# A change to a kernel

A Trainium2 kernel in Tile. Each change is traced through the code before it is run; then its result is given, and at the end why.

## The inputs

From the reference program:

~~~python
D_MODEL = 1024
BATCH = 1
SEQ = 256
DEPTH = 2
GRID_W = 64
CTX_LEN = 256
HEAD_DIM = 64
ATTN_SCALE = HEAD_DIM ** -0.5
CONV_A_CH = D_MODEL // 2
CONV_A_WIDTH = 31
CONV_B_CH = D_MODEL // 2
CONV_B_WIDTH = 3
CONV_SPLITS = [CONV_A_CH, 2 * CONV_A_CH, 2 * CONV_A_CH + CONV_B_CH, 2 * CONV_A_CH + 2 * CONV_B_CH]
CONV_IN_COLS = 2 * CONV_A_CH + 3 * CONV_B_CH
CONV_OUT_ROWS = CONV_A_CH + CONV_B_CH
GQA_Q_HEADS = (D_MODEL // 2) // HEAD_DIM
GQA_KV_HEADS = GQA_Q_HEADS // 4
NA_HEADS = (D_MODEL // 2) // HEAD_DIM
NA_WIN_ROWS = 8
NA_WIN_COLS = 16
Q_BLOCK = 128
ROPE_THETA = 10000.0
ROPE_AXIS_DIM = HEAD_DIM // 2
Q_COLS_C = GQA_Q_HEADS * HEAD_DIM
KV_COLS_C = GQA_KV_HEADS * HEAD_DIM
COLS_D = NA_HEADS * HEAD_DIM
ATTN_SPLITS = [Q_COLS_C, Q_COLS_C + KV_COLS_C, Q_COLS_C + 2 * KV_COLS_C,
               Q_COLS_C + 2 * KV_COLS_C + COLS_D, Q_COLS_C + 2 * KV_COLS_C + 2 * COLS_D]
ATTN_IN_COLS = Q_COLS_C + 2 * KV_COLS_C + 3 * COLS_D
N_GROUPS = 4
DEPTH_2 = 1
def setup_inputs(seed=0):
    out = dict(first_inputs(seed))
    for name, value in second_inputs(seed + 1).items():
        if name != "x":
            out[name + "_2"] = value
    return out
def setup_inputs(seed=0):
    import zlib
    import numpy as np
    out = dict(_drawn_inputs(seed))
    spreads = {}
    factors = {'ctx': 5.836,
     'ada_b': 4.859,
     'conv_a_dw_b': 8.0,
     'conv_a_ln_g': 8.0,
     'conv_a_ln_b': 8.0,
     'q_norm_g': 8.0,
     'k_norm_g': 8.0,
     'na_rel_bias': 8.0,
     'router_b1': 8.0,
     'router_b2': 8.0,
     'b_mod_2': 5.639,
     'norm1_g_2': 6.861,
     'ssm_a_re_2': 64.0,
     'ssm_a_im_2': 64.0,
     'ssm_log_dt_2': 64.0,
     'ssm_b_re_2': 64.0,
     'ssm_b_im_2': 64.0,
     'ssm_c_re_2': 64.0,
     'ssm_c_im_2': 64.0,
     'b_ssm_glu_2': 47.168,
     'kv_norm_g_2': 8.0,
     'idx_k_norm_g_2': 8.0,
     'norm2_g_2': 3.901}
    for name, (base, spread) in spreads.items():
        noise = np.random.default_rng([zlib.crc32(name.encode()), seed]).standard_normal(out[name].shape)
        drawn = base * np.exp(spread * noise) if base else spread * noise
        out[name] = jnp.asarray(drawn.astype(out[name].dtype))
    for name, factor in factors.items():
        out[name] = (out[name] * factor).astype(out[name].dtype)
    return out
~~~

## The kernel

This version passes the check below. Parts that the changes do not touch are left out, as marked.

~~~python
from collections import deque
from contextlib import ExitStack
import numpy as np
import concourse.bass as bass
import concourse.tile as tile
from concourse import mybir
F32 = mybir.dt.float32
F32R = mybir.dt.float32r
I32 = mybir.dt.int32
U32 = mybir.dt.uint32
AF = mybir.ActivationFunctionType
OP = mybir.AluOpType
AX = mybir.AxisListType
PSUM = bass.MemoryType.PSUM
DRAM = bass.MemoryType.DRAM
P = 128
D = 1024
S = 256
NE = 32
SLOTS = 64
ALPHA = 4.0 ** 0.25
BIG = 1.0e30
# ... lines 23 to 28 stand in the diff
PACE = ((2, 3), (1, 1))
def constants():
    n = np.arange(P)
    parts = {}
    parts["ident"] = np.eye(P)
    parts["upper"] = (n[:, None] < n[None, :]).astype(np.float64)
    parts["flip8"] = np.kron(np.eye(2), np.eye(64)[::-1]) * 8.0
    parts["cond"] = (n[:, None] % 32 == np.arange(3)[None, :]).astype(np.float64)
    parts["part"] = n[:, None].astype(np.float64)
    parts["iota"] = np.broadcast_to(np.arange(64)[None, :], (P, 64))
    inv = (np.float32(10000.0) ** (-np.arange(0, 32, 2, dtype=np.float32) / np.float32(32))).astype(np.float32)
    t = np.arange(S)
    ar = (t // 64).astype(np.float32)[:, None] * inv
    ac = (t % 64).astype(np.float32)[:, None] * inv
    cos = np.stack([np.cos(ar), np.cos(ac)], 1).reshape(2, P, 32)
    sin = np.stack([np.sin(ar), np.sin(ac)], 1).reshape(2, P, 32)
    parts["cos"] = cos.transpose(1, 0, 2).reshape(P, 64)
    parts["sin"] = sin.transpose(1, 0, 2).reshape(P, 64)
    q = np.arange(64)
    cs = np.clip(q - 8, 0, 48)
    win = ((q[None, :] >= cs[:, None]) & (q[None, :] < cs[:, None] + 16)).astype(np.float64)
    win = np.concatenate([win[::-1], win[::-1]], 0)
    parts["wneg"] = (win - 1.0) * BIG
    qp = np.arange(S).reshape(2, P).T
    causal = (np.arange(S)[None, None, :] > qp[:, :, None]) * -BIG
    parts["causal"] = np.concatenate([causal[:, 0, 0:P], causal[:, 1]], 1)
    parts["pair"] = ((n[None, :] // 16) % 2 == n[:, None] // 64).astype(np.float64)
    attn = {k: parts.pop(k) for k in ("flip8", "cos", "sin", "wneg")}
    late = {k: parts.pop(k) for k in ("causal", "pair")}
    def pack(parts):
        offs, o = {}, 0
        for k, v in parts.items():
            offs[k] = (o, v.shape[1])
            o += v.shape[1]
        return np.ascontiguousarray(np.concatenate(list(parts.values()), 1).astype(np.float32)), offs
    return pack(parts), pack(attn), pack(late)
(CONST, COFF), (ATTN, AOFF), (LATE, LOFF) = constants()
CONSTS = {"const": CONST, "attnc": ATTN, "late": LATE}
class Kernel:
    def __init__(self, ctx, tc, I, out, dbg=None):
        self.tc, self.nc, self.I, self.out, self.dbg = tc, tc.nc, I, out, dbg or {}
        self.ctx = ctx
        nc = tc.nc
        self.cp = ctx.enter_context(tc.tile_pool(name="const", bufs=1))
# ... lines 73 to 79 stand in the diff
        self.bg = []
        self.fillers = deque()
        self.held = None
# ... lines 83 to 89 stand in the diff
            return w.rearrange("(k p) n -> p k n", p=P)[:, :, c0:c0 + n]
        def mod(w, sec, halves=(0, 1)):
            for s in sec:
                for h in halves:
                    st.append(("mod", pk(w, s * D + h * 512, 512)))
        ada = [I["ada_w"][0], I["ada_w"][1]]
        wm = I["w_mod_2"][0]
        mod(ada[0], [0, 1])
        cw = I["conv_w_in"][0]
        for s, m in ((1, []), (0, []), (3, [2]), (4, [3]), (2, [4])):
            st.append(("conv", pk(cw, s * 512, 512)))
            mod(ada[0], m)
        st.append(("convo", kp(I["conv_w_out"][0], 0, 512)))
        mod(ada[0], [5], [0])
        st.append(("convo", kp(I["conv_w_out"][0], 512, 512)))
        mod(ada[0], [5], [1])
        mod(ada[1], [0])
        def experts(l):
            for e in range(NE):
                st.append(("gate", I["expert_w_gate"][l][e].rearrange("(p k) n -> p k n", p=P)))
                st.append(("up", I["expert_w_up"][l][e].rearrange("(p k) n -> p k n", p=P)))
                st.append(("down", I["expert_w_down"][l][e].rearrange("(p k) n -> p k n", p=P)))
# ... lines 112 to 117 stand in the diff
        for c0, n, m in ((512, 256, ()), (0, 512, ((2, 0), (2, 1), (3, 0))), (1280, 512, ((3, 1),)), (1792, 512, ()),
                         (768, 512, ())):
            st.append(("attn", pk(aw, c0, n)))
            for sec, h in m:
                mod(ada[1], [sec], [h])
        mod(ada[1], [4])
        for h in range(2):
            st.append(("attno", kp(I["attn_w_out"][0], h * 512, 512)))
        mod(ada[1], [5])
        experts(1)
        mod(wm, [0, 1])
        w2 = I["w_in_2"][0]
        st.append(("in2", pk(w2, 0, 512)))
        st += [("space", F32)] * 3
        for c0, n in ((1024, 452), (512, 512)):
            st.append(("in2", pk(w2, c0, n)))
        for s, c0 in ((2, 1476), (3, 2500)):
            for h in range(2):
                mod(wm, [s], [h])
                st.append(("in2", pk(w2, c0 + h * 512, 512)))
        mod(wm, [4])
        wg = I["w_ssm_glu_2"][0]
        for c0 in (1024, 1536, 0, 512):
            st.append(("glu", kp(wg, c0, 512)))
        st.append(("space", F32R))
        for h in range(2):
            st.append(("proj", kp(I["w_attn_proj_2"][0], h * 512, 512)))
        for h in range(2):
            st.append(("out2", kp(I["w_out_2"][0], h * 512, 512)))
        mod(wm, [5])
        for j in range(6):
            n = 512 if j < 5 else 256
            st.append(("ffg", pk(I["w_ffn_gate_2"][0], j * 512, n)))
            st.append(("ffu", pk(I["w_ffn_up_2"][0], j * 512, n)))
            wd = I["w_ffn_down_2"][0]
            st.append(("ffd", wd[j * 512:j * 512 + n, :].rearrange("(k p) n -> p k n", p=P)))
        self.st = st
        self.st_loaded = {}
        self.st_next = 0
# ... lines 157 to 168 stand in the diff
                l, j = ap
                v = self.gather_expert(t, kind, self.ext[l][:, j:j + 1])
# ... lines 171 to 177 stand in the diff
        w = self.I["expert_w_" + kind].rearrange("l e (p k) n -> (l e p) (k n)", p=P)
        self.nc.gpsimd.indirect_dma_start(out=t, out_offset=None, in_=w,
                                          in_offset=bass.IndirectOffsetOnAxis(ap=idx, axis=0))
        return t.rearrange("p (k n) -> p k n", k=4 if kind == "down" else 8)
    def w(self, kind):
        i = self.st_next
        assert self.st[i][0] == kind, (self.st[i][0], kind)
# ... lines 185 to 191 stand in the diff
        while len(self.queue) > LEAD:
            self.pop()
    def pop(self):
        pe, got = self.queue.popleft()
        pe(got)
        self.step()
    def step(self):
        due = [f for n, f in self.deferred if n <= 1]
        self.deferred = [(n - 1, f) for n, f in self.deferred if n > 1]
        for f in due:
            f()
        self.tick()
    def after(self, n, f):
        self.deferred.append((n, f))
    def flush(self):
        while self.queue:
            self.pop()
        while self.deferred:
            self.step()
    def tick(self):
        for g in list(self.bg):
            if next(g, self) is self:
                self.bg.remove(g)
    def slowly(self, g, first, n):
        for _ in range(first):
            yield
        for _ in g:
            for _ in range(n):
                yield
    def paced(self, g, n, m):
        i = 0
        for _ in g:
            yield
            i += 1
            if i % n == 0:
                for _ in range(m - n):
                    yield
    def drain_bg(self):
        while self.bg:
            self.tick()
    def split(self, w):
        a, b = w.shape[1], w.shape[2]
        H = self.hl.tile([P, 1024], F32R, tag="H", name="H")[:, 0:a * b].rearrange("p (a b) -> p a b", a=a)
        L = self.hl.tile([P, 1024], F32R, tag="L", name="L")[:, 0:a * b].rearrange("p (a b) -> p a b", a=a)
        self.act(H, w, AF.Copy)
        self.tt(L, w, H.bitcast(F32), OP.subtract)
        return H, L
    def parts(self, hi, lo, x):
        self.act(hi, x, AF.Copy)
        self.tt(lo, x, hi.bitcast(F32), OP.subtract)
    def features(self, w, c0, n, xh, xl, T, post, bank=None, num=None):
        nk = w.shape[1]
        def pe(HL):
            H, L = HL
            for b in range((n + P - 1) // P):
# ... lines 247 to 257 left out
    def tokens(self, w, num, xh, xl, tiles, post, accs=None, first=True, last=True):
        nk, n = w.shape[1], w.shape[2]
        st = accs if accs is not None else {}
# ... lines 261 to 324 left out
    def setup(self):
        nc, I, cp = self.nc, self.I, self.cp
# ... lines 327 to 336 left out
        for i, n in enumerate(("x", "ctx")):
            nc.sync.dma_start(self.x[:, 2 * i:2 * i + 2], I[n][0].rearrange("(t p) d -> p t d", p=P))
        self.st_fill()
# ... lines 340 to 355 left out
        nc, I, cp = self.nc, self.I, self.cp
# ... lines 357 to 376 left out
    def modsec(self, m, s):
        box = {}
        def pe(w, num, h, k):
# ... lines 380 to 384 left out
            if k == 4:
# ... lines 386 to 391 left out
                self.held.append(end) if self.held is not None else end()
# ... lines 393 to 401 left out
        self.held = []
# ... lines 403 to 406 left out
        self.held = None
    def next_filler(self):
        while self.fillers:
# ... lines 410 to 412 left out
            self.fillers.popleft()
    def fill(self, n):
        ready = deque()
        for i in range(n + LEAD):
            p = self.next_filler() if i < n else None
            if p:
                ready.append((p[1], p[0]() if p[0] else None))
            if ready and (i >= LEAD or i >= n):
                pe, got = ready.popleft()
# ... lines 422 to 445 left out
    def get(self, pool, d, tag, bufs=1):
        t = pool.tile([P, D], F32, tag=tag, bufs=bufs, name=tag)
        self.nc.gpsimd.dma_start(t, d.partition_broadcast(P))
        return t
    def row(self, pool, col, tag, bufs=1):
        return self.get(pool, self.put(col), tag, bufs)
    def bcast_half(self, out, col):
        pd = self.pd()
        for k in range(4):
            self.mm(pd[:, k * P:(k + 1) * P], col[:, k:k + 1].to_broadcast([P, P]), self.c("ident"), True, True)
        self.copy(out, pd.rearrange("m (k p) -> m k p", k=4))
    def load_bcast(self, pool, ap, tag, n=D):
        t = pool.tile([P, n], F32, tag=tag, name=tag)
        self.nc.gpsimd.dma_start(t, ap.partition_broadcast(P))
        return t
    def norm(self, pool, x, out):
        nc = self.nc
        st = pool.tile([P, 2, 6], F32, tag="bn", bufs=2, name="bn")
        mv = pool.tile([P, 2], F32, tag="mv", bufs=2, name="mv")
        for h in range(2):
            nc.vector.bn_stats(st[:, h], x[:, h * 512:(h + 1) * 512])
        nc.vector.bn_aggr(mv, st)
        r = self.rsqrt(pool, mv[:, 1:2], 1, 1.0, 1e-5, "ln")
        self.stt(mv[:, 0:1], mv[:, 0:1], -1.0, r, OP.mult, OP.mult)
        self.act(out, x, AF.Identity, scale=r, bias=mv[:, 0:1])
    def fold(self, pool, l, i, m, s_sc, s_sh, n, tag):
        G = pool.tile([P, 2, 2, 8], F32, tag=tag, bufs=1, name=tag)
        g, b = self.lncol[:, i, l], self.lncol[:, i + 1, l]
        for j in range(n):
            self.tt(G[:, 0, j], g, self.modc[:, m, s_sc, :, j], OP.mult)
            self.tt(G[:, 1, j], b, self.modc[:, m, s_sc, :, j], OP.mult)
            self.tt(G[:, 1, j], G[:, 1, j], self.modc[:, m, s_sh, :, j], OP.add)
        return G
    def transposed(self, x, T, k, nk=8):
        pt = self.pt()
        for t in range(T):
            self.tr(pt[:, t * P:(t + 1) * P], x[:, t].rearrange("t (p k) -> t k p", k=nk)[:, k])
        return pt
    def affine(self, out, a, G, k, T, o=0, vector=0):
        for j in range((T + 1) // 2):
            cs = slice(j * S, (j + 1) * S)
            g, b = G[:, 0, j, k:k + 1], G[:, 1, j, k:k + 1]
            if (k + j + o) % 2 and not vector:
                self.act(out[:, cs], a[:, cs], AF.Identity, scale=g, bias=b)
            else:
                self.ts(out[:, cs], a[:, cs], g, OP.mult, b, OP.add)
    def prepare(self, pool, src, T, G, xh, xl, also=(), vector=0):
        v = {}
        for k in range(10):
            if k < 8:
                v[k] = pool.tile([P, T * P], F32, tag="v", bufs=3, name="v")
                self.affine(v[k], src(k), G, k, T, vector=vector)
            if k in also:
                also[k]()
            if 1 <= k < 9:
                self.act(xh[:, k - 1], v[k - 1], AF.Copy)
            if k > 1:
                self.tt(xl[:, k - 2], v.pop(k - 2), xh[:, k - 2].bitcast(F32), OP.subtract)
# ... lines 504 to 509 stand in the diff
            nc.gpsimd.memset(ones, 1.0 / 512)
            xh = pool.tile([P, 8, 512], F32R, name="xh")
            xl = pool.tile([P, 8, 512], F32R, name="xl")
            ya = pool.tile([P, 4, 512], F32, name="ya")
            tmp = pool.tile([P, 4, 2, S], F32, name="tmp")
            es2 = ExitStack()
            cin = es2.enter_context(tc.tile_pool(name="cin", bufs=1))
            dwr = cin.tile([31, 512], F32, name="dwr")
            nc.gpsimd.dma_start(dwr, I["conv_a_dw_w"][0])
            raw = lambda k: (ya[:, k] if k < 4 else tmp[:, k - 4].rearrange("p s t -> p (s t)"))
            for k in range(8):
                self.copy(raw(k), self.transposed(x, 4, k))
            self.mods(0, (0, 1))
            turn = self.setup2()
            dw = cin.tile([P, 4, 31], F32, name="dw")
            ypad = cin.tile([P, 4, 2, S + 30], F32, name="ypad")
            bpad = cin.tile([P, 2, 2, S + 2], F32, name="bpad")
            nc.gpsimd.memset(ypad, 0.0)
            nc.gpsimd.memset(bpad, 0.0)
            self.flush()
            G = pool.tile([P, 2, 2, 8], F32, name="G")
            for j in range(2):
                nc.vector.tensor_copy(G[:, 0, j], self.modc[:, 0, 1, :, j])
                nc.vector.tensor_copy(G[:, 1, j], self.modc[:, 0, 0, :, j])
            def section(f):
                w, num = self.w("conv")
                def post(c, a):
                    self.after(2, lambda: f(c, a.rearrange("p (s t) -> p s t", s=2)))
                return lambda c: self.features(w, c * P, P, xh, xl, 512, post, None, num if c == 3 else None)
            def view(t, c):
                return t[:, c].rearrange("p (s t) -> p s t", s=2)
            ready = {0, 1}
            def taps(c):
                dg = cin.tile([P, TAPS, P], F32, tag="dg", bufs=1, name="dg")
                for j in range(TAPS):
                    self.act(dg[:, j], self.c("ident"), AF.Copy, scale=dw[:, c, j:j + 1])
                def products(_):
                    a = self.pd()
                    for j in range(TAPS):
                        self.mm(view(a.unsqueeze(1), 0), dg[:, j], ypad[:, c, :, j:j + S], j == 0, j == TAPS - 1)
                    def out():
                        self.act(ya[:, c], a, AF.Identity, bias=self.rcol("conv_a_dw_b", c))
                        ready.add(c)
                    self.after(2, out)
                self.push(None, products)
            def dwconv():
                n = 0
                for c in range(4):
                    v = view(ya, c)
                    while c not in ready:
                        yield
                    if c < 2:
                        self.ts(v, ypad[:, c, :, 0:S], dw[:, c, 0:1], OP.mult, self.rcol("conv_a_dw_b", c), OP.add)
                    for j in range(1 if c < 2 else TAPS, 31):
                        self.stt(v, ypad[:, c, :, j:j + S], dw[:, c, j:j + 1], v, OP.mult, OP.add)
# ... lines 565 to 578 left out
            def value(c, a):
                self.tt(ypad[:, c, :, 15:15 + S], a, tmp[:, c], OP.mult)
                if c == 0:
                    self.bg.append(dwconv())
# ... lines 583 to 606 left out
            mix = es.enter_context(tc.tile_pool(name="mix", bufs=1))
            g1 = [self.row(mix, self.modc[:, 0, 2, :, i], f"g1{i}") for i in range(2)]
            w, num = self.w("convo")
            self.fillers.append(self.modsec(0, 5))
# ... lines 611 to 634 left out
            while self.queue:
                self.pop()
            self.folded(0)
            post = self.mixed(mix, x, 4, 0, g1)
            self.tokens(w[:, 0:4], num, xh, xl, range(4), post(0), accs, False, True)
            w, num = self.w("convo")
            self.tokens(w, num, xh, xl, range(4), post(1))
            while self.queue:
                self.pop()
            self.fillers.append(self.modsec(1, 0))
            self.fill(4)
            self.flush()
    def mixed(self, pool, x, T, l, g1):
        st = pool.tile([P, T, 2, 6], F32, name="bn")
        mv = pool.tile([P, T, 2], F32, name="mv")
        def half(h):
            def post(t, a):
                cs = slice(h * 512, (h + 1) * 512)
                u = pool.tile([P, 512], F32, tag="mo", bufs=2, name="mo")
                self.tt(u, a, g1[t // 2][:, cs], OP.mult)
                if l == 0:
                    self.stt(x[:, t, cs], x[:, t, cs], ALPHA, u, OP.mult, OP.add)
                else:
                    self.tt(x[:, t, cs], x[:, t, cs], u, OP.add)
                self.nc.vector.bn_stats(st[:, t, h], x[:, t, cs])
                if h == 1:
                    self.nc.vector.bn_aggr(mv[:, t], st[:, t])
                    if t == T - 1:
                        self.normed(pool, mv, T, lambda t: x[:, t])
            return post
        return half
    def normed(self, pool, mv, T, src):
        r = self.rsqrt(pool, mv[:, :, 1], T, 1.0, 1e-5, "ln")
        self.stt(mv[:, :, 0], mv[:, :, 0], -1.0, r, OP.mult, OP.mult)
        for t in range(T):
            if t % 2:
                self.act(self.x[:, t], src(t), AF.Identity, scale=r[:, t:t + 1], bias=mv[:, t, 0:1])
            else:
                self.ts(self.x[:, t], src(t), r[:, t:t + 1], OP.mult, mv[:, t, 0:1], OP.add)
    def folded(self, l):
        n = 2 - l
        self.hG = self.fold(self.small, l, 0, l, 4, 3, n, "hG")
    def mixer_out(self, yh, yl, x, T, l, kind):
        with self.tc.tile_pool(name="mix", bufs=1) as pool:
            g1 = [self.row(pool, self.modc[:, l, 2, :, i], f"g1{i}") for i in range(T // 2)]
            self.folded(l)
            post = self.mixed(pool, x, T, l, g1)
            for h in range(2):
                w, num = self.w(kind)
                self.tokens(w, num, yh, yl, range(T), post(h))
            self.flush()
            self.fill(2)
    def moe(self, l, T):
        nc, I, tc = self.nc, self.I, self.tc
        x = self.x
        rt = {}
        es_rw = ExitStack()
        rp = es_rw.enter_context(tc.tile_pool(name="rw", bufs=1, side="right"))
        self.rw = rp.tile([P, 8, 36], F32, name="rw")
# ... lines 694 to 699 stand in the diff
                      cnt=mp.tile([P, NE], F32, name="cnt"), rest=mp.tile([P, NE], F32, name="rest"),
                      nb=mp.tile([P, 1], I32, name="nb"), px=mp.tile([P, T, 2], F32, name="px"),
                      gx=mp.tile([P, T, 2], F32, name="gx"),
                      wts=mp.tile([P, 2, T], F32, name="wts"), pr=mp.tile([P, 2, T], F32, name="pr"),
                      fi=mp.tile([P, 2, T], F32, name="fi"))
            self.ext[l] = mp.tile([P, 2], I32, name="rows")
            self.res = self.x[:, 2:4].rearrange("p t d -> p (t d)").rearrange("p (k n) -> p k n", k=8) if l else \
                mp.tile([P, 8, T * P], F32, name="res")
            with tc.tile_pool(name="route", bufs=1) as rp:
                self.route(rp, l, T, x, hhl, rt)
            es_rw.close()
            with ExitStack() as es2:
                ep = es2.enter_context(tc.tile_pool(name="exp", bufs=1))
                self.experts(ep, l, T, hhl, rt)
            with ExitStack() as es2:
                ep = es2.enter_context(tc.tile_pool(name="over", bufs=1))
                rv = nc.values_load(rt["nb"][0:1, 0:1], min_val=0, max_val=2 * T,
                                    skip_runtime_bounds_check_because="a count of blocks")
                with tc.If(rv > 0):
                    self.overflow(ep, l, T, rv, hhl, rt)
            (self.combine if l else self.combine0)(T)
    def combine0(self, T):
        nc, x = self.nc, self.x
        with self.tc.tile_pool(name="comb", bufs=1) as cp:
            st = cp.tile([P, T, 2, 6], F32, name="bn")
            mv = cp.tile([P, T, 2], F32, name="mv")
            for t in range(T):
                xv = x[:, t].rearrange("t (p k) -> t k p", k=8)
                for u in range(2):
                    a = self.acc()
                    for k in range(4):
                        self.tr(a[:, k * P:(k + 1) * P], self.res[:, 4 * u + k, t * P:(t + 1) * P])
                    nc.vector.bn_stats(st[:, t, u], a)
                    self.act(xv[:, 4 * u:4 * u + 4], a.rearrange("t (k p) -> t k p", k=4), AF.Copy)
                nc.vector.bn_aggr(mv[:, t], st[:, t])
            self.normed(cp, mv, T, lambda t: x[:, t])
    def combine(self, T):
        nc = self.nc
        h = self.x[:, 2:4]
        with self.tc.tile_pool(name="comb", bufs=1) as cp:
            st = cp.tile([P, T, 2, 6], F32, name="bn")
            mv = cp.tile([P, T, 2], F32, name="mv")
            rows = cp.tile([P, 2, 8, P], F32, name="rows")
            v = [[self.acc() for _ in range(2)] for t in range(T)]
            for t in range(T):
                for u in range(2):
                    for k in range(4):
                        self.tr(v[t][u][:, k * P:(k + 1) * P], self.res[:, 4 * u + k, t * P:(t + 1) * P])
                    nc.vector.bn_stats(st[:, t, u], v[t][u])
                nc.vector.bn_aggr(mv[:, t], st[:, t])
            for i in range(2):
                for u in range(2):
                    ks = slice(4 * u, 4 * u + 4)
                    pt = self.pt()
                    for k in range(4 * u, 4 * u + 4):
# ... lines 755 to 795 left out
    def route(self, rp, l, T, x, hhl, rt):
        nc, I = self.nc, self.I
# ... lines 798 to 813 left out
        def back(t):
            for u in range(2):
# ... lines 816 to 821 left out
                los.append((hhl[:, t, 1, ks], v, hhl[:, t, 0, ks].bitcast(F32)))
        back(0)
        for _ in range(2):
            self.tt(*los.pop(0), OP.subtract)
# ... lines 826 to 918 left out
    def experts(self, ep, l, T, hhl, rt):
# ... lines 920 to 927 left out
        st = {}
# ... lines 929 to 1044 left out
        self.bg.append(self.slowly(self.blocks(ep, l, T, rt), 20, 1))
        if l:
            self.bg.append(self.slowly(self.ssm_tables(), 30, 3))
        turn, rest, adds = None, [], []
        for e in range(NB):
# ... lines 1050 to 1052 left out
            more = q + 1 < nq
            for i, p in enumerate(hidden(e, now)):
# ... lines 1055 to 1057 left out
                if adds:
                    self.push(*adds.pop(0))
            while adds:
                self.push(*adds.pop(0))
# ... lines 1062 to 1067 left out
            if j == 1 and more:
                job(onehot, q + 1)
            if j >= 2 and more:
# ... lines 1071 to 1080 left out
        self.fillers.extend(self.modsec(2, s) for s in (0, 1, 5)) if l else \
            self.fillers.extend(self.modsec(1, s) for s in range(1, 6))
# ... lines 1083 to 1088 left out
        while self.queue:
            self.pop()
# ... lines 1091 to 1095 left out
        self.drain_bg()
    def overflow(self, ep, l, T, rv, hhl, rt):
        nc, tc, x = self.nc, self.tc, self.x
        g = ep.tile([64, 512], F32, name="g")
        sg = ep.tile([64, 512], F32, name="sg")
        y = ep.tile([64, D], F32, name="y")
        e = ep.tile([P, 1], F32, name="e")
        rows = ep.tile([P, 1], I32, name="rows")
        px = ep.tile([P, T], F32, name="px")
        gt = ep.tile([P, T], F32, name="gt")
        OH = ep.tile([P, T, SLOTS], F32R, name="OH")
        xs = ep.tile([P, 8, SLOTS], F32, name="xs")
        hT = ep.tile([P, 4, SLOTS], F32, name="hT")
        oT = ep.tile([64, T * P], F32, name="oT")
        og = ep.tile([P, 64], F32, name="og")
        w = ep.tile([P, 4096], F32, name="w")
        def prod(lhs, w, n, cs):
            a = self.acc()[0:64]
            for k in range(n):
                self.mm(a, lhs[:, k], w[:, k, cs], k == 0, k == n - 1)
            return a
        with tc.For_i(0, rv, 1):
            oh, _ = self.pick(ep, l, T, rt, e, rows, px)
            self.gates(ep, T, rt, oh, gt)
            for t in range(T):
                self.ts(OH[:, t], self.c("iota"), px[:, t:t + 1], OP.is_equal)
            for k in range(8):
                pd = self.pd()
                for i in range(2):
                    for t in range(T):
                        self.mm(pd[:, 0:64], hhl[:, t, i, k], OH[:, t], i + t == 0, i == 1 and t == T - 1)
                self.copy(xs[:, k], pd[:, 0:64])
            full = slice(0, 512)
            self.act(sg, prod(xs, self.gather_expert(w, "gate", rows), 8, full), AF.Silu)
            self.tt(g, prod(xs, self.gather_expert(w, "up", rows), 8, full), sg, OP.mult)
            pt = self.pt()
            for j in range(4):
                self.tr(pt[:, j * 64:(j + 1) * 64], g.rearrange("s (p k) -> s k p", k=4)[:, j])
            self.act(hT, pt[:, 0:256].rearrange("p (k s) -> p k s", k=4), AF.Copy)
            wd = self.gather_expert(w, "down", rows)
            for h in range(2):
                cs = slice(h * 512, (h + 1) * 512)
                nc.vector.tensor_copy(y[:, cs], prod(hT, wd, 4, cs))
            yv = y.rearrange("s (p k) -> s k p", k=8)
            pt = self.pt()
            for t in range(T):
                self.ts(og, OH[:, t].bitcast(F32), gt[:, t:t + 1], OP.mult)
                self.tr(pt[0:64, t * P:(t + 1) * P], og)
            nc.vector.tensor_copy(oT, pt[0:64, 0:T * P])
            for k in range(8):
                a = self.acc()[:, 0:T * P]
                self.mm(a, yv[:, k], oT, True, True)
                for i in range(T // 2):
                    r = self.res[:, k, i * S:(i + 1) * S]
                    self.stt(r, a[:, i * S:(i + 1) * S], self.modc[:, l, 5, k:k + 1, i], r, OP.mult, OP.add)
    def attn(self):
# ... lines 1152 to 1157 stand in the diff
            qT = pool.tile([P, 4, S], F32, name="qT")
            kT = pool.tile([P, 512], F32, name="kT")
            vc = pool.tile([P, 4, P], F32, name="vc")
            qdT = pool.tile([P, 4, S], F32, name="qdT")
            kdT = pool.tile([P, 4, 512], F32, name="kdT")
            vd = pool.tile([P, 4, 512], F32, name="vd")
            ag = pool.tile([P, 2, 8], F32, name="ag")
            def residual():
                for i in range(2):
                    self.ts(ag[:, i], self.lncol[:, 2 + i, 0], ALPHA, OP.mult)
                    nc.gpsimd.dma_start(x[:, 2 + i], self.put(ag[:, i]).partition_broadcast(P))
                yield
                for i, op in enumerate((OP.mult, OP.add)):
                    for t in range(2):
                        self.tt(x[:, t], x[:, t], x[:, 2 + i], op)
                        yield
            with tc.tile_pool(name="attni", bufs=1) as ip:
                self.attn_in(ip, x, qT, kT, vc, qdT, kdT, vd, self.slowly(residual(), 1, 8))
            op = es.enter_context(tc.tile_pool(name="attno", bufs=1))
            oh = op.tile([P, 8, S], F32R, name="oh")
            ol = op.tile([P, 8, S], F32R, name="ol")
            self.drain_bg()
            with tc.tile_pool(name="attnh", bufs=1) as hp:
                self.heads(hp, x, qT, kT, vc, qdT, kdT, vd, oh, ol)
            self.fill(4)
            self.flush()
            self.mixer_out(oh, ol, x, 2, 1, "attno")
    def attn_in(self, pool, x, qT, kT, vc, qdT, kdT, vd, residual):
        nc, I = self.nc, self.I
        qg = self.load_bcast(pool, I["q_norm_g"][0], "qg", 64)
        kg = self.load_bcast(pool, I["k_norm_g"][0], "kg", 64)
        xh = pool.tile([P, 8, 512], F32R, name="xh")
        xl = pool.tile([P, 8, 512], F32R, name="xl")
        G = self.fold(pool, 0, 2, 1, 1, 0, 2, "G")
        wk, wq = self.w("attn"), self.w("attn")
        self.prepare(pool, lambda k: self.transposed(x, 4, k), 4, G, xh, xl,
                     {k: lambda: self.fill(1) for k in (4, 5, 6, 7, 8, 9)})
        self.bg.append(residual)
        ks = pool.tile([P, 4, 2, 64], F32, name="ks")
        qs = pool.tile([P, 2, 8, 64], F32, name="qs")
        def rms_rope(v, nt, n, g):
            m = nt * n
            f = v.rearrange("p t h d -> p (t h) d")
            W = pool.tile([P, 16, 64], F32, tag="W", name="W")[:, 0:m]
            self.act(W, f, AF.Square)
            yield
            ss = pool.tile([P, 16], F32, tag="ss", name="ss")[:, 0:m]
            nc.vector.tensor_reduce(out=ss, in_=W, axis=AX.X, op=OP.add)
            r = self.rsqrt(pool, ss, m, 1.0 / 64, 1e-6, f"rr{n}")
            yield
            self.tt(f, f, r.unsqueeze(2).to_broadcast([P, m, 64]), OP.mult)
            self.tt(f, f, g.unsqueeze(1).to_broadcast([P, m, 64]), OP.mult)
            yield
            W = W.rearrange("p (t h) d -> p t h d", h=n)
            for a in range(2):
                tm = pool.tile([P, 2, 8, 16], F32, tag="tm", name="tm")[:, :, 0:n]
# ... lines 1214 to 1244 left out
        def chain():
            yield from keys()
            yield
            while not done:
# ... lines 1249 to 1251 left out
        def post_kv(t, a):
            self.act(ks[:, t], a[:, 0:P].rearrange("p (h d) -> p h d", d=64), AF.Copy)
            self.copy(vc[:, t], a[:, P:2 * P])
            if t == 3:
                self.bg.append(chain())
        def post_q(t, a):
            self.act(qs[:, t].rearrange("p (i a) d -> p a i d", a=2), a.rearrange("p (a i d) -> p a i d", a=2, d=64),
                     AF.Copy)
            if t == 1:
                done.append(1)
# ... lines 1262 to 1276 left out
    def heads(self, hp, x, qT, kT, vc, qdT, kdT, vd, oh, ol):
        nc, I = self.nc, self.I
# ... lines 1279 to 1291 left out
        def head(h, na):
# ... lines 1293 to 1303 left out
            def scores():
# ... lines 1305 to 1307 left out
                for t in range(2):
# ... lines 1309 to 1313 left out
                    ss.append(s)
                self.ts(m, m, -0.125, OP.mult)
                for t in range(2):
# ... lines 1317 to 1319 left out
                    ps.append(p)
# ... lines 1321 to 1360 left out
    def second(self):
        nc, I, tc = self.nc, self.I, self.tc
        h = self.x[:, 2:4]
        with ExitStack() as es:
            pool = es.enter_context(tc.tile_pool(name="sec", bufs=1))
# ... lines 1366 to 1370 left out
            with ExitStack() as es2:
                q1 = es2.enter_context(tc.tile_pool(name="sec1", bufs=1))
                uh = q1.tile([P, 8, S], F32R, name="uh")
                ul = q1.tile([P, 8, S], F32R, name="ul")
                with tc.tile_pool(name="rm", bufs=1) as rp:
                    self.rms_mod(rp, h, uh, ul, 0, 1, 0)
                mp = es2.enter_context(tc.tile_pool(name="mid", bufs=1))
                ga, gb, nums = self.middle(mp, uh, ul, yh, yl, ath, atl)
                self.es_ssm.close()
                gp = es2.enter_context(tc.tile_pool(name="glu", bufs=1))
                g1 = self.row(gp, self.modc[:, 2, 2, :, 0], "g1")
                def blocks(kind, xh, xl, n, f):
                    for hh in range(2):
                        w, num = self.w(kind)
# ... lines 1385 to 1402 left out
                while self.queue:
                    self.pop()
                self.drain_bg()
                space, n5 = self.w("space")
                mh, ml = (space[:, i * 2048:(i + 1) * 2048].rearrange("p (j t) -> p j t", j=8) for i in range(2))
# ... lines 1408 to 1417 left out
                self.done(*nums, n5)
        self.dump("h1", h)
        with ExitStack() as es:
            pool = es.enter_context(tc.tile_pool(name="ffn", bufs=1))
# ... lines 1422 to 1437 left out
            for j in range(6):
# ... lines 1439 to 1442 left out
                hl_ = pool.tile([P, 4, S], F32R, tag="hl", bufs=2, name="hl")
# ... lines 1444 to 1466 left out
                o = pool.tile([P, D], F32, tag="of", bufs=2, name="of")
# ... lines 1468 to 1470 left out
        nc, I, sp = self.nc, self.I, self.sp
# ... lines 1472 to 1489 left out
        are, aim = self.rowt[:, oa:oa + N], self.rowt[:, ob:ob + N]
# ... lines 1491 to 1598 left out
    def ssm(self, mp, space, xsT, yh, yl):
# ... lines 1600 to 1602 left out
        Vs = [space[:, i * 1024:(i + 1) * 1024].rearrange("p (c i t) -> p c i t", c=2, i=2) for i in range(4)]
# ... lines 1604 to 1610 left out
        def inner(half, jj):
            bu = []
            r0 = 32 * jj
            for i in range(2):
# ... lines 1615 to 1619 left out
                bu.append(pa.rearrange("p (c f t) -> p c f t", c=2, t=P))
# ... lines 1621 to 1686 left out
    def middle(self, mp, uh, ul, yh, yl, ath, atl):
        nc, I = self.nc, self.I
# ... lines 1689 to 1699 left out
        (space1, num1), (space2, num2), (space3, num3) = (self.w("space") for _ in range(3))
# ... lines 1701 to 1713 left out
        def post_xs(c, a):
            self.copy(xsT[:, c], a[:, 0:S])
            if c == 3:
                scan.append(self.paced(self.ssm(mp, space1, xsT, yh, yl), *PACE[0]))
# ... lines 1718 to 1744 left out
        def start():
            ready.append(1)
            if len(ready) == 2:
                self.bg.append(self.paced(self.dsa(mp, cz, uk, uv, qiT, ckT, kiT, wi, qT, kT, V, mask, ath, atl),
# ... lines 1749 to 1771 left out
        while self.queue:
            self.pop()
        while scan[0] in self.bg:
# ... lines 1775 to 1814 left out
            rs = slice(64 * (h % 2), 64 * (h % 2) + 64)
            q, k = qT[rs, h // 2], kT[rs, h // 2]
            box = {}
            def scores():
                a = self.acc()
                for t, (cs, nk) in enumerate(spans):
                    self.mm(a[:, cs], q[:, t * P:(t + 1) * P], k[:, 0:nk], True, True)
                p = box["p"] = mp.tile([P, 3 * P], F32, tag="p", bufs=3, name="p")
                m = mp.tile([P, 2], F32, tag="m", bufs=4, name="m")
                su = mp.tile([P, 2], F32, tag="su", bufs=4, name="su")
                self.tt(p, a[:, 0:3 * P], mask, OP.add)
                for t, (cs, nk) in enumerate(spans):
                    nc.vector.tensor_reduce(out=m[:, t:t + 1], in_=p[:, cs], axis=AX.X, op=OP.max)
                self.ts(m, m, -0.125, OP.mult)
                box["m"], box["su"] = m, su
            def exp():
                p, m, su = box["p"], box["m"], box["su"]
                for t, (cs, nk) in enumerate(spans):
                    nc.scalar.activation(p[:, cs], p[:, cs], AF.Exp, scale=0.125, bias=m[:, t:t + 1],
                                         accum_out=su[:, t:t + 1])
            def scale():
                p, su = box["p"], box["su"]
                nc.vector.reciprocal(su, su)
                for t, (cs, nk) in enumerate(spans):
                    self.ts(p[:, cs], p[:, cs], su[:, t:t + 1], OP.mult)
            def turn():
                pt = self.pt()
                for c in (0, P, 2 * P):
                    self.tr(pt[:, c:c + P], box["p"][:, c:c + P])
                pT = box["pT"] = mp.tile([P, 3 * P], F32, tag="pT", bufs=2, name="pT")
                self.act(pT, pt[:, 0:3 * P], AF.Copy)
            def values():
                pT = box["pT"]
                pv = self.acc()
                self.mm(pv[rs, 0:S], V[:, 0, h * 64:(h + 1) * 64], pT[:, 0:S], True, False)
                self.mm(pv[rs, P:S], V[:, 1, h * 64:(h + 1) * 64], pT[:, S:3 * P], False, True)
                self.parts(ath[rs, h // 2], atl[rs, h // 2], pv[rs, 0:S])
            return scores, exp, scale, turn, values
        heads = [head(h) for h in range(8)]
        for i in range(SPACING * 7 + 5):
            for h in range(8):
                if 0 <= i - SPACING * h < 5:
                    heads[h][i - SPACING * h]()
            yield
    def run(self):
        nc, I, tc = self.nc, self.I, self.tc
        self.ext = {}
        self.small = self.ctx.enter_context(tc.tile_pool(name="small", bufs=1))
        self.x = self.small.tile([P, 4, D], F32, name="x")
        self.setup()
        self.conv()
        self.dump("x1", self.x)
        self.moe(0, 4)
        self.dump("x2", self.x)
        self.attn()
        self.dump("x3", self.x[:, 0:2])
# ... lines 1871 to 1876 stand in the diff
    "conv_a_dw_w", "conv_a_dw_b", "conv_a_ln_g", "conv_a_ln_b", "conv_b_dw_w", "attn_w_in", "attn_w_out",
    "q_norm_g", "k_norm_g", "na_rel_bias", "router_w1", "router_b1", "router_w2", "router_b2", "expert_w_gate",
    "expert_w_up", "expert_w_down", "c_2", "w_mod_2", "b_mod_2", "norm1_g_2", "w_in_2", "ssm_a_re_2",
    "ssm_a_im_2", "ssm_log_dt_2", "ssm_b_re_2", "ssm_b_im_2", "ssm_c_re_2", "ssm_c_im_2", "ssm_d_2",
    "w_ssm_glu_2", "b_ssm_glu_2", "kv_norm_g_2", "idx_k_norm_g_2", "w_uk_2", "w_uv_2", "w_attn_proj_2",
    "w_out_2", "norm2_g_2", "w_ffn_gate_2", "w_ffn_up_2", "w_ffn_down_2", "final_g_2",
]
def body(nc, tc, I, out, dbg=None):
    with ExitStack() as ctx:
        ctx.enter_context(tc.manual_schedule())
        Kernel(ctx, tc, I, out, dbg).run()
def kernel(**inputs):
    import concourse.bacc as bacc
    from concourse.bass_utils import run_bass_kernel_spmd
    nc = bacc.Bacc("TRN2", target_bir_lowering=False, num_devices=1)
    arrays, I = {}, {}
    for name in INS + list(CONSTS):
        a = CONSTS[name] if name not in inputs else np.ascontiguousarray(inputs[name])
        arrays[f"in_{name}_dram"] = a
        I[name] = nc.dram_tensor(f"in_{name}_dram", a.shape, mybir.dt.from_np(a.dtype), kind="ExternalInput").ap()
    out = nc.dram_tensor("out_0_dram", (1, S, D), F32, kind="ExternalOutput").ap()
    with tile.TileContext(nc) as tc:
        body(nc, tc, I, out)
    r = run_bass_kernel_spmd(nc, [arrays], core_ids=[0])
    return r.results[0]["out_0_dram"]
~~~

## The check

Each version is built for the chip and then run in the instruction-level simulator with its race detector on. The run must end, and the outputs must be finite and agree with the reference within bounds. A version can fail by a data race, a semaphore race, a deadlock, NaN or inf, wrong values, a read of memory that it has not written, or a refusal by the build. The simulator fills memory that was never written with NaN and refuses most reads of bytes that still belong to an earlier tile. Tile gives a tile its slot at its first write; tiles of one tag take their slots in the order in which the code first writes them, while other ready work may be reordered; a deadlock over slots is found when the kernel is built.

## Change 1, to the kernel above

~~~diff
--- before.py
+++ after.py
@@ -23,6 +23,7 @@
 NRING = 5
 LEAD = 2
 EXTRA = (2, 1)
+MORE = (1, 1)
 SPACING = 3
 TAPS = 8
 ATAPS = {(1, 0): 2, (1, 2): 3}
@@ -73,7 +74,6 @@
         self.ring = ctx.enter_context(tc.tile_pool(name="ring", bufs=1))
         self.ps = ctx.enter_context(tc.tile_pool(name="ps", bufs=1, space=PSUM))
         self.dr = ctx.enter_context(tc.tile_pool(name="dr", bufs=1, space=DRAM))
-        self.hl = ctx.enter_context(tc.tile_pool(name="hl", bufs=LEAD + 1))
         self.flip = 0
         self.queue = deque()
         self.deferred = []
@@ -83,7 +83,7 @@
         self.build_stream()
     def build_stream(self):
         I = self.I
-        st = []
+        st, ends = [], []
         def pk(w, c0, n):
             return w.rearrange("(p k) n -> p k n", p=P)[:, :, c0:c0 + n]
         def kp(w, c0, n):
@@ -112,6 +112,7 @@
             for j in range(EXTRA[l]):
                 for kind in ("gate", "up", "down"):
                     st.append((kind, (l, j)))
+            ends.append(len(st))
         experts(0)
         mod(ada[1], [1])
         aw = I["attn_w_in"][0]
@@ -157,12 +158,22 @@
         self.st_emit = 0
         self.st_slot = {}
         self.st_free = deque(range(NRING))
-        self.st_queue = self.nc.sync
+        self.st_ends = ends
+        self.st_more = deque()
+        self.st_end = 0
+    def more_slots(self, pool, l):
+        self.ring2 = pool
+        self.st_more = deque(range(NRING, NRING + MORE[l]))
+        self.st_end = self.st_ends[l]
+        self.st_fill()
     def st_fill(self):
-        while self.st_emit < len(self.st) and self.st_free and self.st_queue:
+        while self.st_emit < len(self.st):
+            more = self.st_more and self.st_emit < self.st_end
+            if not more and not self.st_free:
+                return
             kind, ap = self.st[self.st_emit]
-            slot = self.st_slot[self.st_emit] = self.st_free.popleft()
-            t = self.ring.tile([P, 4096], ap if kind == "space" else F32, tag=f"w{slot}", name="w")
+            slot = self.st_slot[self.st_emit] = (self.st_more if more else self.st_free).popleft()
+            t = (self.ring2 if more else self.ring).tile([P, 4096], ap if kind == "space" else F32, tag=f"w{slot}", name="w")
             if kind == "space":
                 v = t
             elif isinstance(ap, tuple):
@@ -171,7 +182,7 @@
             else:
                 a, b = ap.shape[1], ap.shape[2]
                 v = t[:, 0:a * b].rearrange("p (a b) -> p a b", a=a)
-                self.st_queue.dma_start(v, ap)
+                self.nc.sync.dma_start(v, ap)
             self.st_loaded[self.st_emit] = v
             self.st_emit += 1
     def gather_expert(self, t, kind, idx):
@@ -185,7 +196,9 @@
         self.st_next += 1
         return self.st_loaded.pop(i), i
     def done(self, *nums):
-        self.st_free.extend(self.st_slot.pop(i) for i in nums)
+        for i in nums:
+            slot = self.st_slot.pop(i)
+            (self.st_free if slot < NRING else self.st_more).append(slot)
         self.st_fill()
     def push(self, pre, pe):
         self.queue.append((pe, pre() if pre else None))
@@ -504,6 +517,7 @@
     def conv(self):
         nc, I, tc = self.nc, self.I, self.tc
         with ExitStack() as es:
+            self.hl = es.enter_context(tc.tile_pool(name="hl", bufs=LEAD + 1))
             pool = es.enter_context(tc.tile_pool(name="conv", bufs=1))
             x = self.x
             ones = pool.tile([P, P], F32, name="ones")
@@ -694,6 +708,8 @@
         nc.gpsimd.dma_start(self.rw[:, :, 0:4], I["router_w1"][l].rearrange("(p k) n -> p k n", p=P))
         nc.gpsimd.dma_start(self.rw[:, :, 4:36], I["router_w2"][l].rearrange("(p k) n -> p k n", p=P))
         with ExitStack() as es:
+            if MORE[l]:
+                self.more_slots(es.enter_context(tc.tile_pool(name="ring2", bufs=1)), l)
             mp = es.enter_context(tc.tile_pool(name="moe", bufs=1))
             hhl = mp.tile([P, T, 2, 8, P], F32R, name="hhl")
             rt.update(posm=mp.tile([P, T, NE], F32, name="posm"), gA=mp.tile([P, T, NE], F32, name="gA"),
@@ -1152,6 +1168,7 @@
         nc, I, tc = self.nc, self.I, self.tc
         x = self.x
         with ExitStack() as es:
+            self.hl = es.enter_context(tc.tile_pool(name="hl", bufs=LEAD + 1))
             pool = es.enter_context(tc.tile_pool(name="attn", bufs=1))
             self.asb = pool.tile([P, ATTN.shape[1]], F32, name="asb")
             nc.gpsimd.dma_start(self.asb, I["attnc"])
@@ -1871,6 +1888,7 @@
         self.es_ssm = ExitStack()
         self.sp = self.es_ssm.enter_context(tc.tile_pool(name="ssm", bufs=1, side="right"))
         self.moe(1, 2)
+        self.hl = self.ctx.enter_context(tc.tile_pool(name="hl", bufs=LEAD + 1))
         self.second()
 INS = [
     "x", "c", "ctx", "c_ctx", "ada_w", "ada_b", "ln1_g", "ln1_b", "ln2_g", "ln2_b", "conv_w_in", "conv_w_out",
~~~

### Trace

1. The hunks, in order.
- `MORE = (1, 1)`: one extra weight slot per MoE layer.
- `__init__`: the kernel-long pool `hl` (tags `H`, `L`, `bufs=LEAD + 1` = 3) is removed.
- `build_stream`: adds the list `ends`.
- `experts(l)`: appends `len(st)` to `ends` after the `EXTRA[l]` entries.
- Stream state: `st_queue` goes; `st_ends`, `st_more`, `st_end` and `more_slots` come; `st_fill` takes slot 5 (tag `w5`, pool `ring2`, [128, 4096]) while `st_emit < st_end`.
- `st_fill`: the DMA is issued as `self.nc.sync.dma_start`.
- `done`: slots below `NRING` return to `st_free`, others to `st_more`.
- `conv`: opens its own `hl` in `es`.
- `moe`: opens `ring2` first in `es` and calls `more_slots`.
- `attn`: opens its own `hl` in `es`.
- `run`: opens `hl` in `self.ctx` before `second()`.

2. The DMA queue. The old value was `self.st_queue = self.nc.sync`, so the queue is the same, and the copy is still fp32 to fp32. The old loop also tested `and self.st_queue`. Any other assignment to that name would lie in lines left out; no printed line makes one.

3. Indices. Before `experts(0)` the stream holds 4 mod, 5 conv, 6 mod, 2 convo, 2 mod and 2 mod entries: 21, indices 0 to 20. Layer 0 adds 96 + 2·3 = 102, so `ends[0]` = 123. Then 2 mod, 5 attn with 4 mod, 2 mod, 2 attno and 2 mod: 17 entries, 123 to 139. Layer 1 adds 96 + 3 = 99, so `ends[1]` = 239.

4. First trips in `moe(0)`. `conv` ends with `modsec(1, 0)`, `fill(4)` and `flush()`; this fill takes the steps of entries 18 and 19. With those done, slots 0 to 4 hold 20 to 24 and `st_emit` = 25. `more_slots` sets `st_more` = [5] and `st_end` = 123, so entry 25 goes into `w5` and `st_fill` returns with both deques empty. `done(21)` frees a ring slot for 27; `done(24, 25)` returns 5, which takes 29. Six slots rotate. In the middle, `done(60, 61)` gives slot 5 entry 65. Can the new `w5` tile overwrite a weight still in use? It is created only inside `done`, after the readers of the old one are traced, and with `bufs=1` Tile orders the write behind the release of the old tile.

5. Last trips. With in-order release slot 5 takes 25 + 6k, and 25 + 96 = 121 is the last entry but one of layer 0, an "up" entry. After `done(122)`, `st_emit` is at least 123, `more` is false, and slot 5 stays in `st_more`. Does a `ring2` tile outlive its pool? Only entries below 123 enter it, and all of them are gate, up or down entries (or the remains of 19, 20, long emitted), consumed in `self.experts` inside `es`. Until the next `more_slots`, entries 123 onward go through `self.ring` alone. In `attn`, `st_emit < 123` is false on every call, so the closed `ring2` is never asked for a tile.

6. Layer 1. After `mixer_out`, `fill(2)` leaves at most the mod entries 138, 139 outstanding; ring prefetch has already emitted past them. `more_slots` resets `st_more` to [5] and `st_end` to 239, so `w5` begins with an expert entry and ends at or below 238. The "space" entries follow 239 and therefore stay in `ring`, as does the F32R one.

7. The gathered entries. Entries 117 to 122 are tuples and read `self.ext[l][:, j:j + 1]`. With one more slot, entry 117 is emitted at `done(111, 112)` instead of at the `done(110)` behind it, one release earlier. Is `self.ext[0]` written by then? The tile is created in `moe` before `route`; `more_slots` runs before that line but emits only entry 25. The printed candidate for its writer is `self.slowly(self.blocks(ep, l, T, rt), 20, 1)`, which starts after 20 steps and advances once every two. Entry 111 is the gate of expert 30, 90 entries into the layer, each consumed through `push` and `pop`, which tick the background. The body of `blocks` is left out, so the exact count cannot be formed; the shift is one entry at a point far beyond step 20. The destination of `gather_expert` in `w5` is an SBUF fp32 tile, legal for a GpSimd indirect DMA.

8. Slot deadlock. The `w5` DMAs sit on the Sync queue in stream order with the others. Each waits for the readers of the previous `w5` tile, and those readers need only lower-numbered entries, whose DMAs are issued earlier on that queue. The first, entry 25, may land on addresses that `hl` or `conv` held; it then waits for work of `conv`, which needs nothing behind it. No cycle forms. `overflow` uses its own tile `w` and calls neither `w()` nor `done`, so no ring tile is created inside the `If` or the loop.

9. The scope of `hl`. `split` is the only printed user of `self.hl`. `setup` runs before any `hl` exists; its printed lines are two loads and `st_fill()`. In `conv` the pool opens first and closes last, after the final `self.flush()`, so no queued `pe` keeps an `H` or `L`. In `attn`, `mixer_out` flushes and then `fill(2)` drains its own `ready` deque: for i = 0, 1 it fetches, for i = 2, 3 it pops, all inside `es`. Does anything in `moe` call `split` on the closed pool? The printed `route`, `experts`, `overflow` and `combine` lines do not: `overflow` multiplies `w` directly, and `modsec` has `pe(w, num, h, k)` taking the weight itself. The expert bodies are left out. `second()` finds a fresh `hl` from `run`.

10. Pool nesting. `ring2` opens after `rw`, which is on the right side, and closes with `es`. The last `hl` sits on the left above `small`, while `ssm` is on the right, so `self.es_ssm.close()` inside `second` is unaffected, and `self.ctx` closes `hl` first.

11. Space per partition. `hl` is 2 tags × 3 × 4096 B = 24576 B; `ring2` is 4096 × 4 = 16384 B. During `moe` the total falls by 8192 B. During `conv`, `attn` and `second` the sizes are those of the passing version, with `hl` above `small` instead of below it. `H` and `L` are written in full by `act` and `tt` before use, so new addresses bring no stale read.

12. Weighing. No printed line leads to a fault. The remaining risks, in order: a `split` call inside the unseen MoE code, which would be refused at build; the one-entry-earlier read of `self.ext`; a changed release order near the end of a layer. The riskiest new access is the write into `w5` near the close of `ring2`, and `more = self.st_more and self.st_emit < self.st_end` closes it. The version is expected to pass.

Verdict before the run: it passes the check (chance of passing: 82 in 100).

### Result

The version passed the check.

## Why change 1 passed

A near version deadlocked:

~~~text
DeadlockException: Deadlock detected!
Tile w_7666 (needed by I-7667, InstDMACopy from kernel.py::185) is waiting for a slot of tag 'w5' of pool 'ring2' (bufs=1); all of that tag's slots are held by w_7579.
If the tiles on a line above must be live at the same time, raise bufs= for their tag or give some of them another tag.
  line 1916, in kernel: with tile.TileContext(nc) as tc:
~~~

From that version to this one:

~~~diff
--- before.py
+++ after.py
@@ -164,5 +164,5 @@
     def more_slots(self, pool, l):
         self.ring2 = pool
-        self.st_more.extend(range(NRING, NRING + MORE[l]))
+        self.st_more = deque(range(NRING, NRING + MORE[l]))
         self.st_end = self.st_ends[l]
         self.st_fill()
~~~

The weak place is the extra slot `w5`: its tag lives in `ring2` with `bufs=1`, so the number 5 may stand at most once in `st_more`, or two live tiles ask for one slot.

`done` returns every slot not below `NRING` to `st_more`. Once `st_emit` reaches `st_end`, `more` is false, so after layer 0 the 5 stays in the deque. In the passing version `self.st_more = deque(range(NRING, NRING + MORE[l]))` discards it when `moe(1, 2)` calls `more_slots`, leaving [5].

The near version has `self.st_more.extend(...)`. Layer 0 is the same, since the deque starts empty; layer 1 gets [5, 5]. `st_fill` then creates two `w5` tiles in a row with no `done` between them. Both 5s then stay in circulation, each returned by its own `done`. The message reports this clash on the tag: `w_7666`, needed by the DMA `I-7667`, waits for tag 'w5', held by `w_7579`. The message does not say which entries these are. Their numbers lie 87 apart, while a tile and its DMA differ by one, so they may be a later pair than the first two. The holder is released only after its readers run. They likely need work that stands behind the blocked DMA on the Sync queue, or ring tiles still ahead of it in the stream; the message does not print the cycle.

The rule, one live tile per `bufs=1` tag, comes from the message; the single 5 comes from the code. The deadlock is found at build, so no program reached a chip.

The trace in hindsight. At least two details are false, and neither touches the verdict. Step 7 says that `blocks` "advances once every two" steps, but `slowly` with `n = 1` yields once per advance, so after the first 20 steps it advances on every step. Step 8 puts the `w5` DMAs on the Sync queue, but a gathered entry in `w5`, entry 121 by the trace's own count, is issued by `nc.gpsimd.indirect_dma_start`.

Step 6 decided it: "`more_slots` resets `st_more` to [5]", after step 5 noted that slot 5 stays in `st_more`. It did not say that a second 5 would deadlock. The counts hold: 21, 123, 140, 239, and 121 = 25 + 6·16.

Steps 2, 7 and 9 rested on left-out lines; step 5 assumed in-order `done`; step 6 assumed at most entries 138 and 139 outstanding. The pass settles, at the build, that the MoE code does not fail on a closed `hl` and that space fits, and, in the simulator, that `self.ext` is written before the earlier gather.

To carry over. When a change adds a phase-scoped slot to a hand-kept free list whose numbers become `bufs=1` tags, count how often each number stands in the list at the second entry of the phase, after `done` has returned it. A duplicate asks for two live tiles of one tag.
